# A change to a kernel

A Trainium2 kernel in Tile for eight cores. Each change is traced through the code before it is run; then its result is given, and at the end why.

## The inputs

From the reference program:

~~~python
D_MODEL = 2048
BATCH = 1
SEQ = 256
DEPTH = 1
GRID_W = 64
CTX_LEN = 256
MLA_HEADS = 8
Q_LORA = 512
KV_LORA = 256
NOPE_DIM = 128
ROPE_DIM = 64
V_DIM = 128
QK_DIM = NOPE_DIM + ROPE_DIM
ROPE_THETA = 10000.0
Q_BLOCK = 128
CHUNK = 128
SGU_GROUPS = 8
SGU_WIDTH = 1024
SGU_GROUP_DIM = SGU_WIDTH // SGU_GROUPS
D_FF = ((8 * D_MODEL // 3 + 255) // 256) * 256
N_BRANCH = 2
N_MOD = 6
EPS = 1e-6
OFF_KVC = Q_LORA
OFF_U = OFF_KVC + KV_LORA + ROPE_DIM
OFF_V = OFF_U + SGU_WIDTH
OFF_GATE = OFF_V + SGU_WIDTH
IN_COLS = OFF_GATE + N_BRANCH * D_MODEL
kernel_name = "hybrid_mla_sgu_prefix_dit_block"
_first_inputs = setup_float32
_narrow_inputs = setup_float32
~~~

The reference program's inputs, by name, type and shape, before any split over the cores:

~~~text
x: bfloat16 [1, 256, 2048]
c: bfloat16 [1, 2048]
ctx: bfloat16 [1, 256, 2048]
c_ctx: bfloat16 [2048]
w_mod: bfloat16 [1, 2048, 12288]
b_mod: bfloat16 [1, 12288]
norm1_g: bfloat16 [1, 2048]
w_in: bfloat16 [1, 2048, 6976]
q_norm_g: bfloat16 [1, 512]
kv_norm_g: bfloat16 [1, 256]
w_uq: bfloat16 [1, 512, 1536]
w_ukv: bfloat16 [1, 256, 2048]
qk_norm_q: bfloat16 [1, 192]
qk_norm_k: bfloat16 [1, 192]
sgu_norm_g: bfloat16 [1, 1024]
sgu_norm_b: bfloat16 [1, 1024]
w_spatial: bfloat16 [1, 8, 128, 128]
b_spatial: bfloat16 [1, 8, 128]
w_br_attn: bfloat16 [1, 1024, 2048]
w_br_sgu: bfloat16 [1, 1024, 2048]
w_out: bfloat16 [1, 2048, 2048]
norm2_g: bfloat16 [1, 2048]
w_ffn_in: bfloat16 [1, 2048, 11264]
w_ffn_out: bfloat16 [1, 5632, 2048]
~~~

## The kernel

This version passes the check below. Parts that the changes do not touch are left out, as marked.

~~~python
import contextlib
import ml_dtypes
import numpy as np
from concourse import bass, mybir
F32 = mybir.dt.float32
BF = mybir.dt.bfloat16
ALU = mybir.AluOpType
AF = mybir.ActivationFunctionType
AX = mybir.AxisListType
G8 = [list(range(8))]
EPS = 1e-6
WINDOW = 1100 * 1024
ALL = ("core_a", "core_b", "hbm")
def input_shard_spec():
    return {
        "x": (None, None, ALL),
        "ctx": (None, None, ALL),
        "w_uq": (None, None, ALL),
        "w_ukv": (None, None, ALL),
        "w_spatial": (None, ALL, None, None),
        "b_spatial": (None, ALL, None),
        "sgu_norm_g": (None, ALL),
# ... lines 23 to 55 left out
def kernel(tc, ins, outs):
    nc = tc.nc
    out = outs[0]
    V, S, P, PE = nc.vector, nc.scalar, nc.gpsimd, nc.tensor
# ... lines 60 to 62 left out
    with contextlib.ExitStack() as es:
# ... lines 64 to 69 left out
        def sb(name, shape, dt=BF):
            return pool.tile(shape, dt, name=name)
        def wt(name, shape, offset):
            return wp.tile(shape, BF, name=name, offset=offset)
        cnt = [0]
        def tmp(shape, dt=BF):
            cnt[0] += 1
            return tp.tile(shape, dt, name=f"tmp{cnt[0]}", tag="tmp")
        def mmt(shape, dt=F32):
            cnt[0] += 1
            return pm.tile(shape, dt, name=f"mm{cnt[0]}", tag="mm")
        def smt(shape, dt=F32):
            cnt[0] += 1
            return ps.tile(shape, dt, name=f"sm{cnt[0]}", tag="sm")
        loads = []
        def load(dst, src, nbytes=131072, after=None):
            ins = nc.sync.dma_start(out=dst, in_=src)
            total = nbytes
            dep = mybir.DependencyInfo(mybir.DependencyClass.Sync, mybir.DependencyReason.DATA)
            for name, n in reversed(loads):
                total += n
                if total > WINDOW:
                    tc.add_manual_dep(ins.ins, name, dep, reason="load window")
                    break
            if after is not None:
                tc.add_manual_dep(ins.ins, after.ins.name, dep, reason="behind the exchange")
            loads.append((ins.ins.name, nbytes))
        warm_in = sb("warm_in", [128, 512])
        V.memset(warm_in[:], 0.0)
        def warm(n):
            pw_ = smt([128, 512])
            for _ in range(n):
                PE.matmul(pw_[:], lhsT=warm_in[:, 0:128], rhs=warm_in[:], start=True, stop=True)
        RA, RB, RC, RD = 0, 16384, 45056, 69632
        ss_all = sb("ss_all", [128, 8, 4], F32)
        lrecv = sb("lrecv", [128, 8, 288])
        lat_all = sb("lat_all", [128, 8, 288])
        hx_all = sb("hx_all", [128, 8, 512])
        vs_all = sb("vs_all", [128, 8, 4], F32)
        oT_all = sb("oT_all", [128, 8, 256])
        sT_all = sb("sT_all", [128, 8, 256])
        m_all = sb("m_all", [128, 2, 8, 256])
        y_all = sb("y_all", [128, 2, 8, 260])
        y2_all = sb("y2_all", [128, 2, 8, 1], F32)
        fr = m_all
        fin = hx_all
        vecs = sb("vecs", [25, 128])
        P.memset(vecs[:], 0.0)
        wm_v = ins["w_mod"][0].rearrange("(p j) (i n) -> p j i n", j=16, i=6)
        cT = sb("cT", [128, 2, 16])
# ... lines 120 to 126 left out
        S.dma_start(out=xs[:], in_=ins["x"][0].rearrange("(t p) f -> p t f", p=128))
        S.dma_start(out=cs[:], in_=ins["ctx"][0].rearrange("(t p) f -> p t f", p=128))
        S.dma_start(out=cT[:, 0, :], in_=ins["c"][0].rearrange("(p j) -> p j", p=128))
        S.dma_start(out=cT[:, 1, :], in_=ins["c_ctx"].rearrange("(p j) -> p j", p=128))
        P.dma_start(out=const[:], in_=const_d[:, :])
        for r0, n, w, src in (
            (0, 2, 128, ins["norm1_g"][0].rearrange("(r n) -> r n", n=128)),
            (2, 2, 128, ins["norm2_g"][0].rearrange("(r n) -> r n", n=128)),
# ... lines 135 to 139 left out
        ):
            P.dma_start(out=vecs[r0:r0 + n, 0:w], in_=src)
        wm1 = wt("wm1", [128, 16, 2, 256], RA)
        j0 = 0
        for nj in (4, 4, 4, 2, 2):
            for i in range(2):
# ... lines 146 to 155 left out
        win_v = ins["w_in"][0].rearrange("(j p) n -> p j n", p=128)
        def load_win(c0, n, base, step, jn, after=None, qs=(0, 1, 2, 3)):
            for q in qs:
                load(win[:, q * jn:(q + 1) * jn, c0:c0 + n],
                     win_v[:, q * jn:(q + 1) * jn, bass.ds(pid * step + base, n)], 262144, after)
# ... lines 161 to 171 left out
        ones = sb("ones", [128, 128])
# ... lines 173 to 176 left out
        V.memset(mhalf[:], -0.5)
        def rsqrt_small(dst, src, n):
            P.tensor_tensor(dst, src, mhalf[:, 0:n], op=ALU.pow)
        with tc.collective(
            replica_groups=G8, sems=18,
            shared_outs=[t[:] for t in (ss_all, lrecv, lat_all, hx_all, vs_all, oT_all, sT_all, m_all, y_all, y2_all)],
        ) as cc:
            sems = list(cc.sems)
            def allgather(dst, src, pattern="R p f -> S p R f"):
                sem = sems.pop(0)
                inc = cc.remote_dma_broadcast_einops(dst, src, remote_sem=sem, repeat=pattern)
                trig = cc.last_trigger
                cc.wait_inc(sem, inc, acquire=[dst])
                return trig
            def alltoall(dst, src):
                sem = sems.pop(0)
                inc = cc.remote_dma_broadcast_einops(dst, src, remote_sem=sem, rearrange="R p S f -> S p R f")
                cc.wait_inc(sem, inc, acquire=[dst])
            ss = sb("ss", [128, 4], F32)
            for t in range(2):
# ... lines 197 to 199 left out
            th = sb("th", [128, 2, 16], F32)
# ... lines 201 to 208 left out
            vec = sb("vec", [128, 25], F32)
# ... lines 210 to 225 left out
            pmod = smt([128, 4, 2])
            def mod_part1(js):
                for j in js:
                    for i in range(2):
                        for b in range(2):
                            PE.matmul(pmod[:, 2 * i + b, :], lhsT=wm1[:, j, i, 128 * b:128 * b + 128], rhs=sc[:, j, :],
                                      start=(j == 0 and i == 0 and b == 0), stop=(j == 15), skip_group_check=True)
# ... lines 233 to 319 left out
            V.tensor_copy(lat[:], pls[:])
            trig = allgather(lat_all[:], lat[:])
            load_win(0, 128, 832, 128, 4, trig, (2, 3))
            load(wsp[:], ins["w_spatial"][0, 0], 65536)
            load(bsp[:], ins["b_spatial"][0], 1024)
            load(gsg[:, 0, :], ins["sgu_norm_g"][0:1, :].broadcast_to([128, 128]), 65536)
            load(gsg[:, 1, :], ins["sgu_norm_b"][0:1, :].broadcast_to([128, 128]), 65536)
            load_win(256, 256, 2880, 256, 4)
            load_win(512, 256, 4928, 256, 4)
            def slot(s, n=1):
                return lat_all[:, :, 32 * s:32 * (s + n)].rearrange("p R (s i) -> p s R i", i=32)
            def hchunk(k):
                return hx_all[:, k // 2, 256 * (k % 2):256 * (k % 2) + 256]
            warm(5)
            vg = sb("vg", [128, 2, 128], F32)
            vst = sb("vst", [128, 4], F32)
            for t in range(2):
                pvv = mmt([128, 128])
                for k in range(16):
                    PE.matmul(pvv[:], lhsT=hchunk(k)[:, 128 * t:128 * t + 128], rhs=win[:, k, 128:256],
                              start=(k == 0), stop=(k == 15))
                S.activation(vg[:, t, :], pvv[:], AF.Gelu, accum_out=vst[:, t:t + 1])
            for t in range(2):
                S.activation(tmp([128, 128])[:], vg[:, t, :], AF.Square, accum_out=vst[:, 2 + t:3 + t])
            allgather(vs_all[:], vst[:])
            wba = wt("wba", [128, 8, 256], RC + 16384)
            wbs = wt("wbs", [128, 8, 256], RC + 20480)
            wo = wt("wo", [128, 16, 256], RD)
            wm20 = wt("wm20", [128, 16, 2, 256], RA)
            blocks = {2: wm20[:, :, 0, :], 4: wm20[:, :, 1, :], 3: wt("wm23", [128, 16, 256], RC)[:],
                      5: sb("wm25", [128, 16, 256])[:]}
            def load_mod(i, after=None):
                for q in range(4):
                    load(blocks[i][:, 4 * q:4 * q + 4, :], wm_v[:, 4 * q:4 * q + 4, i, bass.ds(pid * 256, 256)], 262144,
                         after)
            def load_rows(w, nm, nj):
                for q in range(nj // 4):
                    load(w[:, 4 * q:4 * q + 4, :],
                         ins[nm][0].rearrange("(j p) n -> p j n", p=128)[:, 4 * q:4 * q + 4, :], 262144)
            load_rows(wba, "w_br_attn", 8)
            load_rows(wbs, "w_br_sgu", 8)
            load_mod(2)
            load_mod(4)
            load_rows(wo, "w_out", 16)
            gt = sb("gt", [128, 4, 256])
            def gate(b):
                pg = mmt([128, 256])
                for k in range(16):
                    PE.matmul(pg[:], lhsT=win[:, k, 256 + 128 * b:384 + 128 * b], rhs=hchunk(k),
                              start=(k == 0), stop=(k == 15))
                return lambda: S.activation(gt[:, b, :], pg[:], AF.Tanh, scale=0.5)
            def u_part():
                pu = mmt([128, 256])
                for k in range(16):
                    PE.matmul(pu[:], lhsT=win[:, k, 0:128], rhs=hchunk(k), start=(k == 0), stop=(k == 15))
                ug = sb("ug", [128, 256], F32)
                S.activation(ug[:], pu[:], AF.Gelu)
                return ug
            m2 = sb("m2", [128, 8], F32)
            def mod2(i):
                pm2 = smt([128, 2])
                for j in range(16):
                    for b in range(2):
                        PE.matmul(pm2[:, b:b + 1], lhsT=blocks[i][:, j, 128 * b:128 * b + 128],
                                  rhs=sc[:, j, 0:1], start=(j == 0 and b == 0), stop=(j == 15), skip_group_check=True)
                V.tensor_tensor(m2[:, 2 * i - 4:2 * i - 2], pm2[:], vec[:, 13 + 2 * i:15 + 2 * i], op=ALU.add)
            kvl = sb("kvl", [128, 4, 256])
            krl = sb("krl", [128, 256])
            skv = tmp([128, 5, 256])
            sqc = tmp([128, 4, 256])
            V.tensor_copy(kvl[:].rearrange("p s (R i) -> p s R i", i=32), slot(4, 4))
            V.tensor_copy(krl[:].rearrange("p (R i) -> p R i", i=32), slot(8)[:, 0])
            V.tensor_tensor(skv[:, 4, :], krl[:], krl[:], op=ALU.mult)
            V.tensor_tensor(skv[:, 0:4, :], kvl[:], kvl[:], op=ALU.mult)
            pqn = mmt([128, 256])
            pqr = mmt([128, 256])
            for j in range(4):
                PE.matmul(pqn[:], lhsT=wq[:, j, 0:128], rhs=slot(j)[:, 0], start=(j == 0), stop=(j == 3))
            pkv = [mmt([128, 2, 256]) for _ in range(2)]
            for t in range(4):
                for j in range(2):
                    PE.matmul(pkv[t // 2][:, t % 2, :], lhsT=kvl[:, 2 * (t // 2) + j, 128 * (t % 2):128 * (t % 2) + 128],
                              rhs=wkv[:, j, :], start=(t % 2 == 0 and j == 0), stop=(j == 1), skip_group_check=True)
            pst = smt([128, 2, 4])
            for t in range(4):
                c = slice(128 * (t % 2), 128 * (t % 2) + 128)
                PE.matmul(pst[:, 1, t:t + 1], lhsT=skv[:, 4, c], rhs=const[:, 384 + t // 2:385 + t // 2],
                          start=(t == 0), stop=True, skip_group_check=True)
                for j in range(2):
                    PE.matmul(pst[:, 0, t:t + 1], lhsT=skv[:, 2 * (t // 2) + j, c], rhs=ones[:, 0:1],
                              start=False, stop=(j == 1), skip_group_check=True)
            for j in range(4):
                PE.matmul(pqr[:], lhsT=wq[:, j, 128:256], rhs=slot(j)[:, 0], start=(j == 0), stop=(j == 3))
            pkr = mmt([128, 4, 128])
            for t in range(4):
                g = t // 2
                PE.matmul(pkr[:, t, :], lhsT=krl[:, 128 * (t % 2):128 * (t % 2) + 128],
                          rhs=const[:, 128 + 128 * g:256 + 128 * g], start=(t == 0), stop=True, skip_group_check=True)
            s1 = sb("s1", [128, 4], F32)
            for t in range(4):
# ... lines 420 to 496 left out
            for t in range(2):
                c = slice(128 * t, 128 * t + 128)
                sc_ = mmt([128, 512])
                PE.matmul(sc_[:], lhsT=qn[:, c], rhs=kn[:], start=True, stop=False)
                PE.matmul(sc_[:], lhsT=qr[:, c], rhs=kr[:], start=False, stop=True)
                psc.append(sc_)
            pw = smt([128, 128], BF)
            PE.transpose(pw[:], wsp[:], ident)
            gate_done = [gate(0)]
# ... lines 506 to 509 left out
            dg = [sb(f"dg{t}", [128, 128]) for t in range(2)]
            pr = [tmp([128, 512]) for t in range(2)]
            for t in range(2):
                V.reduce_max(mx[t][:], psc[t][:], axis=AX.X)
                V.scalar_tensor_tensor(nb[t][:], mx[t][:], -1.0, rq[:, t:t + 1], op0=ALU.mult, op1=ALU.mult)
                S.activation(pr[t][:], psc[t][:], AF.Exp, scale=rq[:, t:t + 1], bias=nb[t][:, 0:1],
                             accum_out=sm[t][:, 0:1])
            vs = sb("vs", [128, 4], F32)
            V.reduce_sum(vs[:], vs_all[:].rearrange("p r f -> p f r"), axis=AX.X)
            mu = sb("mu", [128, 2], F32)
            V.tensor_scalar_mul(mu[:], vs[:, 0:2], 1.0 / 1024)
            var = sb("var", [128, 2], F32)
            mu2 = sb("mu2", [128, 2], F32)
            V.tensor_tensor(mu2[:], mu[:], mu[:], op=ALU.mult)
            V.scalar_tensor_tensor(var[:], vs[:, 2:4], 1.0 / 1024, mu2[:], op0=ALU.mult, op1=ALU.subtract)
            V.tensor_scalar(var[:], var[:], 0.0, EPS, op0=ALU.max, op1=ALU.add)
            rstd = sb("rstd", [128, 2], F32)
            rsqrt_small(rstd[:], var[:], 2)
            ppt = []
            for t in range(2):
                V.reciprocal(rs[t][:], sm[t][:])
                V.tensor_scalar_mul(dg[t][:], ident, rs[t][:, 0:1])
                p_ = mmt([128, 4, 128])
                for kb in range(4):
                    PE.matmul(p_[:, kb, :], lhsT=pr[t][:, 128 * kb:128 * kb + 128], rhs=dg[t][:], start=(kb == 0),
                              stop=True, skip_group_check=True)
                ppt.append(p_)
            S.copy(pT[:, :, 0:128], ppt[0][:])
            V.tensor_copy(pT[:, :, 128:256], ppt[1][:])
            wsT = sb("wsT", [128, 128])
            S.copy(wsT[:], pw[:])
            gate_done[0]()
            po = mmt([128, 256])
            for t in range(2):
                c = slice(128 * t, 128 * t + 128)
                for kb in range(4):
                    PE.matmul(po[:, c], lhsT=vv[:, kb, :], rhs=pT[:, kb, c], start=(t == 0 and kb == 0), stop=(kb == 3),
                              skip_group_check=True)
            oT = sb("oT", [128, 256])
            V.tensor_copy(oT[:], po[:])
            allgather(oT_all[:], oT[:])
            vn = sb("vn", [128, 2, 128])
            vh = tmp([128, 2, 128], F32)
            for t in range(2):
                V.tensor_scalar(vh[:, t, :], vg[:, t, :], mu[:, t:t + 1], rstd[:, t:t + 1], op0=ALU.subtract, op1=ALU.mult)
            for t in range(2):
                V.tensor_tensor(vh[:, t, :], vh[:, t, :], gsg[:, 0, :], op=ALU.mult)
            for t in range(2):
                V.tensor_tensor(vn[:, t, :], vh[:, t, :], gsg[:, 1, :], op=ALU.add)
            gate(1)()
            pmx = mmt([128, 256])
            for t in range(2):
                c = slice(128 * t, 128 * t + 128)
                PE.matmul(pmx[:, c], lhsT=vn[:, t, :], rhs=wsT[:], start=(t == 0), stop=False, skip_group_check=True)
                PE.matmul(pmx[:, c], lhsT=ones[0:1, :], rhs=bsp[0:1, :], start=False, stop=True, skip_group_check=True)
            sT = sb("sT", [128, 256])
            V.tensor_tensor(sT[:], pmx[:], ug[:], op=ALU.mult)
            allgather(sT_all[:], sT[:])
            gate(2)()
            gate(3)()
            mT = sb("mT", [128, 2, 2, 128])
            xn = sb("xn", [128, 2, 256], F32)
            y = sb("y", [128, 2, 2, 130])
            V.memset(y[:, :, :, 128:130], 0.0)
            pbr = []
            for w, src in ((wba, oT_all), (wbs, sT_all)):
                for th in range(2):
                    c = slice(128 * th, 128 * th + 128)
                    dst = mmt([128, 2, 128])
                    for b in range(2):
                        for hh in range(8):
                            PE.matmul(dst[:, b, :], lhsT=w[:, hh, 128 * b:128 * b + 128], rhs=src[:, hh, c],
                                      start=(b == 0 and hh == 0), stop=(hh == 7), skip_group_check=True)
                    pbr.append(dst)
            for th in range(2):
                c = slice(128 * th, 128 * th + 128)
                pa, pb = pbr[th], pbr[2 + th]
                ma = tmp([128, 2, 128], F32)
                mb = tmp([128, 2, 128], F32)
                V.scalar_tensor_tensor(ma[:], gt[:, 0:2, c], 1.0, pa[:], op0=ALU.add, op1=ALU.mult)
                V.scalar_tensor_tensor(mb[:], gt[:, 2:4, c], 1.0, pb[:], op0=ALU.add, op1=ALU.mult)
                V.tensor_tensor(mT[:, th], ma[:], mb[:], op=ALU.add)
                trig = allgather(m_all[:, th], mT[:, th].rearrange("p b t -> p (b t)"))
                if th == 0:
                    load_mod(3, trig)
                    wfi = wt("wfi", [128, 16, 1408], RA)
                    wfi_v = ins["w_ffn_in"][0].rearrange("(j p) n -> p j n", p=128)
                    wfo = wt("wfo", [128, 6, 2048], RC)
                    def load_ffn(q0, q1, after):
                        for c0, n, jn, qs in ((0, 256, 4, q0), (256, 448, 2, q1)):
                            for q in qs:
                                for hf in range(2):
                                    load(wfi[:, jn * q:jn * q + jn, 704 * hf + c0:704 * hf + c0 + n],
                                         wfi_v[:, jn * q:jn * q + jn, bass.ds(pid * 704 + 5632 * hf + c0, n)],
                                         256 * n * jn, after)
                        if q1:
                            for j in range(6):
                                n = 128 if j < 5 else 64
                                for hf in range(2):
                                    load(wfo[0:n, j, 1024 * hf:1024 * hf + 1024],
                                         ins["w_ffn_out"][0, 128 * j:128 * j + n, 1024 * hf:1024 * hf + 1024], 2048 * n)
                            load_mod(5)
                    load_ffn(range(1), (), None)
            mod2(2)
            mod2(4)
            g1h = sb("g1h", [128, 2], F32)
            V.tensor_scalar_mul(g1h[:], m2[:, 0:2], 0.5)
            A2 = sb("A2", [128, 2], F32)
            V.scalar_tensor_tensor(A2[:], m2[:, 4:6], 1.0, vec[:, 2:4], op0=ALU.add, op1=ALU.mult)
            warm(4)
            r2 = sb("r2", [128, 2, 128], F32)
            for th in range(2):
                c = slice(128 * th, 128 * th + 128)
                sq2 = tmp([128, 2, 128])
                pw_ = mmt([128, 2, 128])
                for b in range(2):
                    for k in range(16):
                        PE.matmul(pw_[:, b, :], lhsT=wo[:, k, 128 * b:128 * b + 128],
                                  rhs=m_all[:, th, k // 2, 128 * (k % 2):128 * (k % 2) + 128],
                                  start=(b == 0 and k == 0), stop=(k == 15), skip_group_check=True)
                if th == 1:
                    mod2(3)
                    V.tensor_copy(y[:, 1, :, 128], m2[:, 2:4])
                for b in range(2):
                    V.scalar_tensor_tensor(xn[:, b, c], pw_[:, b, :], g1h[:, b:b + 1], xT[:, b, c], op0=ALU.mult,
                                           op1=ALU.add)
                    if b == 0:
                        S.activation(y[:, th, b, 0:128], xn[:, b, c], AF.Copy, scale=A2[:, b:b + 1])
                    else:
                        V.tensor_scalar_mul(y[:, th, b, 0:128], xn[:, b, c], A2[:, b:b + 1])
                trig = allgather(y_all[:, th], y[:, th].rearrange("p b t -> p (b t)"))
                if th == 0:
                    load_ffn(range(1, 4), range(8), trig)
                S.activation(sq2[:], xn[:, :, c], AF.Square)
                p2 = smt([128, 1])
                for b in range(2):
                    PE.matmul(p2[:], lhsT=sq2[:, b, :], rhs=ones[:, 0:1], start=(b == 0), stop=(b == 1))
                s2 = sb(f"s2{th}", [128, 1], F32)
                V.tensor_copy(s2[:], p2[:])
                allgather(y2_all[:, th], s2[:])
            S.activation(tmp([128, 1], F32)[:], mhalf[:, 0:1], AF.Silu)
            xnt = sb("xnt", [128, 2, 256], F32)
            for t in range(2):
                px = smt([128, 256])
                for b in range(2):
                    PE.transpose(px[:, 128 * b:128 * b + 128], xn[:, b, 128 * t:128 * t + 128], ident32[:])
                S.copy(xnt[:, t, :], px[:])
            warm(6)
            w5 = sb("w5", [128, 16, 128])
            act = sb("act", [128, 6, 256])
            V.memset(act[64:128, 5, :], 0.0)
            shc = sb("shc", [128, 12], F32)
            def norm2(th):
                r2c = sb(f"r2c{th}", [128, 1], F32)
                V.reduce_sum(r2c[:], y2_all[:, th].rearrange("p r f -> p (r f)"), axis=AX.X)
                V.tensor_scalar(r2c[:], r2c[:], 1.0 / 2048, EPS, op0=ALU.mult, op1=ALU.add)
                rsqrt_small(r2c[:], r2c[:], 1)
                dr = tmp([128, 128], F32)
                V.tensor_scalar_mul(dr[:], ident32[:], r2c[:, 0:1])
                pr2 = smt([128, 128])
                PE.matmul(pr2[:], lhsT=ones32[:], rhs=dr[:], start=True, stop=True)
                V.tensor_copy(r2[:, th, :], pr2[:])
            def w_a(j, k):
                return wfi[:, k, 128 * j:128 * j + 128]
            def w_b(j, k):
                return wfi[:, k, 704 + 128 * j:832 + 128 * j]
            def w_t(j, k):
                return w5[:, k, :]
            def ffn_in(cols, th):
                N = 128 + th
                per = 4 - th
                banks, views = [], []
                for g in range(0, len(cols), per):
                    n = min(per, len(cols) - g)
                    bank = mmt([128, n, N])
                    views += [bank[:, e, :] for e in range(n)]
                for k in range(16):
                    rhs = y_all[:, th, k // 2, 130 * (k % 2):130 * (k % 2) + N]
                    for e, (w, j) in enumerate(cols):
                        PE.matmul(views[e], lhsT=w(j, k), rhs=rhs, start=(k == 0 and e % per == 0), stop=(k == 15),
                                  skip_group_check=True)
                return views
            def shifts(j, a_, b_):
                n = 128 if j < 5 else 64
                V.tensor_copy(shc[0:n, 2 * j:2 * j + 1], a_[:, 128:129])
                V.tensor_copy(shc[0:n, 2 * j + 1:2 * j + 2], b_[:, 128:129])
            def swiglu(j, th, a_, b_):
                c = slice(128 * th, 128 * th + 128)
                n = 128 if j < 5 else 64
                lo = 128 - n
                ta = tmp([n, 128], F32)
                V.tensor_tensor(ta[:], a_[:, 0:128], r2[0:n, th, :], op=ALU.mult)
                sa = tmp([n, 128], F32)
                S.activation(sa[:], ta[:], AF.Silu, bias=shc[0:n, 2 * j:2 * j + 1])
                tb = tmp([n, 128], F32)
                V.tensor_tensor(tb[:], b_[:, 0:128], r2[lo:lo + n, th, :], op=ALU.mult)
                V.scalar_tensor_tensor(act[0:n, j, c], tb[:], shc[0:n, 2 * j + 1:2 * j + 2], sa[:],
                                       op0=ALU.add, op1=ALU.mult)
            def pairs(views, js):
                return [(j, views[2 * e], views[2 * e + 1]) if j < 5 else (j, views[2 * e][0:64], views[2 * e][64:128])
                        for e, j in enumerate(js)]
            cols0 = [(w, j) for j in (0, 1) for w in (w_a, w_b)]
            cols1 = [(w, j) for j in (2, 3, 4) for w in (w_a, w_b)] + [(w_t, 5)]
            v00 = pairs(ffn_in(cols0, 0), (0, 1))
            norm2(0)
            v01 = pairs(ffn_in(cols0, 1), (0, 1))
            norm2(1)
            for p in v01:
                shifts(*p)
            for (j, a_, b_), (_, a1, b1) in zip(v00, v01):
                swiglu(j, 0, a_, b_)
                swiglu(j, 1, a1, b1)
            for q in range(8):
                for hf in range(2):
                    P.tensor_copy(w5[:, 2 * q:2 * q + 2, 64 * hf:64 * hf + 64],
                                  wfi[:, 2 * q:2 * q + 2, 704 * hf + 640:704 * hf + 704])
            v11 = pairs(ffn_in(cols1, 1), (2, 3, 4, 5))
            v10 = pairs(ffn_in(cols1, 0), (2, 3, 4, 5))
            P.memset(wfo[64:128, 5, :], 0.0)
            for p in v11:
                shifts(*p)
            for (j, a_, b_) in v11:
                swiglu(j, 1, a_, b_)
            for (j, a_, b_) in v10:
                swiglu(j, 0, a_, b_)
            pP = wt("pP", [128, 2, 2048], RD)
            fo = sb("fo", [128, 2, 256])
            fin_v = fin[:].rearrange("p r (t f) -> p t r f", t=2)
            g2r = sb("g2r", [128, 256], F32)
            def ffn_out(t, q):
                pf = mmt([128, 512])
                for j in range(6):
                    PE.matmul(pf[:], lhsT=act[:, j, 128 * t:128 * t + 128], rhs=wfo[:, j, 512 * q:512 * q + 512],
                              start=(j == 0), stop=(j == 5))
                if q % 2 == 0:
                    V.tensor_copy(pP[:, t, 512 * q:512 * q + 512], pf[:])
                else:
                    S.copy(pP[:, t, 512 * q:512 * q + 512], pf[:])
                if q == 3:
                    alltoall(fr[:, t], pP[:, t, :].rearrange("p (S f) -> p S f", S=8))
            def g2_row():
                mod2(5)
                dg2 = tmp([128, 2, 128], F32)
                for b in range(2):
                    V.tensor_scalar_mul(dg2[:, b, :], ident32[:], m2[:, 6 + b:7 + b])
                pg2 = smt([128, 256])
                for b in range(2):
                    PE.matmul(pg2[:, 128 * b:128 * b + 128], lhsT=ones32[:], rhs=dg2[:, b, :], start=(b == 0),
                              stop=True, skip_group_check=True)
                V.tensor_copy(g2r[:], pg2[:])
            def finish(t):
                pz = smt([128, 256])
                for r in range(8):
                    PE.matmul(pz[:], lhsT=ident, rhs=fr[:, t, r, :], start=(r == 0), stop=(r == 7))
                gg = tmp([128, 256], F32)
                V.tensor_tensor(gg[:], pz[:], g2r[:], op=ALU.mult)
                V.tensor_tensor(fo[:, t, :], gg[:], xnt[:, t, :], op=ALU.add)
                allgather(fin_v[:, t], fo[:, t, :])
                nc.sync.dma_start(out=out[0, 128 * t:128 * t + 128, :].rearrange("p (r f) -> p r f", r=8),
                                  in_=fin_v[:, t])
            for q in range(4):
                ffn_out(1, q)
            g2_row()
            for q in range(2):
                ffn_out(0, q)
            finish(1)
            for q in range(2, 4):
                ffn_out(0, q)
            warm(9)
            finish(0)
~~~

## The check

Each version is built for the chip and then run in the instruction-level simulator with its race detector on. The run must end, and the outputs must be finite and agree with the reference within bounds. A version can fail by a data race, a semaphore race, a deadlock, NaN or inf, wrong values, a read of memory that it has not written, or a refusal by the build. The simulator fills memory that was never written with NaN and refuses most reads of bytes that still belong to an earlier tile. Tile gives a tile its slot at its first write; tiles of one tag take their slots in the order in which the code first writes them, while other ready work may be reordered; a deadlock over slots is found when the kernel is built.

## Change 1, to the kernel above

~~~diff
--- before.py
+++ after.py
@@ -109,8 +109,8 @@
         oT_all = sb("oT_all", [128, 8, 256])
         sT_all = sb("sT_all", [128, 8, 256])
         m_all = sb("m_all", [128, 2, 8, 256])
-        y_all = sb("y_all", [128, 2, 8, 260])
-        y2_all = sb("y2_all", [128, 2, 8, 1], F32)
+        y_all = sb("y_all", [128, 2, 8, 264])
+        y2_all = sb("y2_all", [128, 8, 1], F32)
         fr = m_all
         fin = hx_all
         vecs = sb("vecs", [25, 128])
@@ -348,19 +348,20 @@
             wm20 = wt("wm20", [128, 16, 2, 256], RA)
             blocks = {2: wm20[:, :, 0, :], 4: wm20[:, :, 1, :], 3: wt("wm23", [128, 16, 256], RC)[:],
                       5: sb("wm25", [128, 16, 256])[:]}
-            def load_mod(i, after=None):
-                for q in range(4):
+            def load_mod(i, after=None, qs=range(4)):
+                for q in qs:
                     load(blocks[i][:, 4 * q:4 * q + 4, :], wm_v[:, 4 * q:4 * q + 4, i, bass.ds(pid * 256, 256)], 262144,
                          after)
             def load_rows(w, nm, nj):
                 for q in range(nj // 4):
                     load(w[:, 4 * q:4 * q + 4, :],
                          ins[nm][0].rearrange("(j p) n -> p j n", p=128)[:, 4 * q:4 * q + 4, :], 262144)
+            load_mod(2)
+            load_mod(4)
             load_rows(wba, "w_br_attn", 8)
             load_rows(wbs, "w_br_sgu", 8)
-            load_mod(2)
-            load_mod(4)
             load_rows(wo, "w_out", 16)
+            load_mod(3, None, range(1))
             gt = sb("gt", [128, 4, 256])
             def gate(b):
                 pg = mmt([128, 256])
@@ -376,13 +377,15 @@
                 S.activation(ug[:], pu[:], AF.Gelu)
                 return ug
             m2 = sb("m2", [128, 8], F32)
-            def mod2(i):
-                pm2 = smt([128, 2])
-                for j in range(16):
+            def mod2(i, j0=0, j1=16, pm2=None):
+                pm2 = pm2 or smt([128, 2])
+                for j in range(j0, j1):
                     for b in range(2):
                         PE.matmul(pm2[:, b:b + 1], lhsT=blocks[i][:, j, 128 * b:128 * b + 128],
                                   rhs=sc[:, j, 0:1], start=(j == 0 and b == 0), stop=(j == 15), skip_group_check=True)
-                V.tensor_tensor(m2[:, 2 * i - 4:2 * i - 2], pm2[:], vec[:, 13 + 2 * i:15 + 2 * i], op=ALU.add)
+                if j1 == 16:
+                    V.tensor_tensor(m2[:, 2 * i - 4:2 * i - 2], pm2[:], vec[:, 13 + 2 * i:15 + 2 * i], op=ALU.add)
+                return pm2
             kvl = sb("kvl", [128, 4, 256])
             krl = sb("krl", [128, 256])
             skv = tmp([128, 5, 256])
@@ -526,6 +529,7 @@
             rstd = sb("rstd", [128, 2], F32)
             rsqrt_small(rstd[:], var[:], 2)
             ppt = []
+            pm2 = mod2(2, 0, 12)
             for t in range(2):
                 V.reciprocal(rs[t][:], sm[t][:])
                 V.tensor_scalar_mul(dg[t][:], ident, rs[t][:, 0:1])
@@ -539,6 +543,7 @@
             wsT = sb("wsT", [128, 128])
             S.copy(wsT[:], pw[:])
             gate_done[0]()
+            mod2(2, 12, 16, pm2)
             po = mmt([128, 256])
             for t in range(2):
                 c = slice(128 * t, 128 * t + 128)
@@ -569,21 +574,19 @@
             gate(3)()
             mT = sb("mT", [128, 2, 2, 128])
             xn = sb("xn", [128, 2, 256], F32)
-            y = sb("y", [128, 2, 2, 130])
-            V.memset(y[:, :, :, 128:130], 0.0)
-            pbr = []
-            for w, src in ((wba, oT_all), (wbs, sT_all)):
-                for th in range(2):
-                    c = slice(128 * th, 128 * th + 128)
+            y = sb("y", [128, 2, 2, 132])
+            V.memset(y[:, :, :, 128:132], 0.0)
+            for th in range(2):
+                c = slice(128 * th, 128 * th + 128)
+                pbr = []
+                for w, src in ((wba, oT_all), (wbs, sT_all)):
                     dst = mmt([128, 2, 128])
                     for b in range(2):
                         for hh in range(8):
                             PE.matmul(dst[:, b, :], lhsT=w[:, hh, 128 * b:128 * b + 128], rhs=src[:, hh, c],
                                       start=(b == 0 and hh == 0), stop=(hh == 7), skip_group_check=True)
                     pbr.append(dst)
-            for th in range(2):
-                c = slice(128 * th, 128 * th + 128)
-                pa, pb = pbr[th], pbr[2 + th]
+                pa, pb = pbr
                 ma = tmp([128, 2, 128], F32)
                 mb = tmp([128, 2, 128], F32)
                 V.scalar_tensor_tensor(ma[:], gt[:, 0:2, c], 1.0, pa[:], op0=ALU.add, op1=ALU.mult)
@@ -591,7 +594,7 @@
                 V.tensor_tensor(mT[:, th], ma[:], mb[:], op=ALU.add)
                 trig = allgather(m_all[:, th], mT[:, th].rearrange("p b t -> p (b t)"))
                 if th == 0:
-                    load_mod(3, trig)
+                    load_mod(3, trig, range(1, 4))
                     wfi = wt("wfi", [128, 16, 1408], RA)
                     wfi_v = ins["w_ffn_in"][0].rearrange("(j p) n -> p j n", p=128)
                     wfo = wt("wfo", [128, 6, 2048], RC)
@@ -610,17 +613,19 @@
                                          ins["w_ffn_out"][0, 128 * j:128 * j + n, 1024 * hf:1024 * hf + 1024], 2048 * n)
                             load_mod(5)
                     load_ffn(range(1), (), None)
-            mod2(2)
             mod2(4)
             g1h = sb("g1h", [128, 2], F32)
             V.tensor_scalar_mul(g1h[:], m2[:, 0:2], 0.5)
             A2 = sb("A2", [128, 2], F32)
             V.scalar_tensor_tensor(A2[:], m2[:, 4:6], 1.0, vec[:, 2:4], op0=ALU.add, op1=ALU.mult)
-            warm(4)
             r2 = sb("r2", [128, 2, 128], F32)
+            def sumsq(sq):
+                p2 = smt([128, 1])
+                for b in range(2):
+                    PE.matmul(p2[:], lhsT=sq[:, b, :], rhs=ones[:, 0:1], start=(b == 0), stop=(b == 1))
+                return p2
             for th in range(2):
                 c = slice(128 * th, 128 * th + 128)
-                sq2 = tmp([128, 2, 128])
                 pw_ = mmt([128, 2, 128])
                 for b in range(2):
                     for k in range(16):
@@ -628,7 +633,9 @@
                                   rhs=m_all[:, th, k // 2, 128 * (k % 2):128 * (k % 2) + 128],
                                   start=(b == 0 and k == 0), stop=(k == 15), skip_group_check=True)
                 if th == 1:
+                    p2 = sumsq(sq2)
                     mod2(3)
+                    V.tensor_copy(y[:, 1, 0, 130:132].bitcast(F32), p2[:])
                     V.tensor_copy(y[:, 1, :, 128], m2[:, 2:4])
                 for b in range(2):
                     V.scalar_tensor_tensor(xn[:, b, c], pw_[:, b, :], g1h[:, b:b + 1], xT[:, b, c], op0=ALU.mult,
@@ -640,98 +647,125 @@
                 trig = allgather(y_all[:, th], y[:, th].rearrange("p b t -> p (b t)"))
                 if th == 0:
                     load_ffn(range(1, 4), range(8), trig)
+                sq2 = tmp([128, 2, 128])
                 S.activation(sq2[:], xn[:, :, c], AF.Square)
-                p2 = smt([128, 1])
-                for b in range(2):
-                    PE.matmul(p2[:], lhsT=sq2[:, b, :], rhs=ones[:, 0:1], start=(b == 0), stop=(b == 1))
-                s2 = sb(f"s2{th}", [128, 1], F32)
-                V.tensor_copy(s2[:], p2[:])
-                allgather(y2_all[:, th], s2[:])
             S.activation(tmp([128, 1], F32)[:], mhalf[:, 0:1], AF.Silu)
             xnt = sb("xnt", [128, 2, 256], F32)
-            for t in range(2):
+            def transpose_xn(t):
                 px = smt([128, 256])
                 for b in range(2):
                     PE.transpose(px[:, 128 * b:128 * b + 128], xn[:, b, 128 * t:128 * t + 128], ident32[:])
                 S.copy(xnt[:, t, :], px[:])
-            warm(6)
             w5 = sb("w5", [128, 16, 128])
             act = sb("act", [128, 6, 256])
             V.memset(act[64:128, 5, :], 0.0)
-            shc = sb("shc", [128, 12], F32)
             def norm2(th):
                 r2c = sb(f"r2c{th}", [128, 1], F32)
-                V.reduce_sum(r2c[:], y2_all[:, th].rearrange("p r f -> p (r f)"), axis=AX.X)
+                src = y_all[:, 1, :, 130:132].bitcast(F32) if th == 0 else y2_all[:]
+                V.reduce_sum(r2c[:], src.rearrange("p r f -> p (r f)"), axis=AX.X)
                 V.tensor_scalar(r2c[:], r2c[:], 1.0 / 2048, EPS, op0=ALU.mult, op1=ALU.add)
                 rsqrt_small(r2c[:], r2c[:], 1)
                 dr = tmp([128, 128], F32)
                 V.tensor_scalar_mul(dr[:], ident32[:], r2c[:, 0:1])
                 pr2 = smt([128, 128])
                 PE.matmul(pr2[:], lhsT=ones32[:], rhs=dr[:], start=True, stop=True)
-                V.tensor_copy(r2[:, th, :], pr2[:])
+                S.copy(r2[:, th, :], pr2[:])
             def w_a(j, k):
                 return wfi[:, k, 128 * j:128 * j + 128]
             def w_b(j, k):
                 return wfi[:, k, 704 + 128 * j:832 + 128 * j]
             def w_t(j, k):
                 return w5[:, k, :]
-            def ffn_in(cols, th):
-                N = 128 + th
-                per = 4 - th
-                banks, views = [], []
-                for g in range(0, len(cols), per):
-                    n = min(per, len(cols) - g)
-                    bank = mmt([128, n, N])
-                    views += [bank[:, e, :] for e in range(n)]
-                for k in range(16):
-                    rhs = y_all[:, th, k // 2, 130 * (k % 2):130 * (k % 2) + N]
-                    for e, (w, j) in enumerate(cols):
-                        PE.matmul(views[e], lhsT=w(j, k), rhs=rhs, start=(k == 0 and e % per == 0), stop=(k == 15),
-                                  skip_group_check=True)
-                return views
-            def shifts(j, a_, b_):
-                n = 128 if j < 5 else 64
-                V.tensor_copy(shc[0:n, 2 * j:2 * j + 1], a_[:, 128:129])
-                V.tensor_copy(shc[0:n, 2 * j + 1:2 * j + 2], b_[:, 128:129])
-            def swiglu(j, th, a_, b_):
-                c = slice(128 * th, 128 * th + 128)
-                n = 128 if j < 5 else 64
-                lo = 128 - n
-                ta = tmp([n, 128], F32)
-                V.tensor_tensor(ta[:], a_[:, 0:128], r2[0:n, th, :], op=ALU.mult)
-                sa = tmp([n, 128], F32)
-                S.activation(sa[:], ta[:], AF.Silu, bias=shc[0:n, 2 * j:2 * j + 1])
-                tb = tmp([n, 128], F32)
-                V.tensor_tensor(tb[:], b_[:, 0:128], r2[lo:lo + n, th, :], op=ALU.mult)
-                V.scalar_tensor_tensor(act[0:n, j, c], tb[:], shc[0:n, 2 * j + 1:2 * j + 2], sa[:],
-                                       op0=ALU.add, op1=ALU.mult)
-            def pairs(views, js):
-                return [(j, views[2 * e], views[2 * e + 1]) if j < 5 else (j, views[2 * e][0:64], views[2 * e][64:128])
-                        for e, j in enumerate(js)]
+            class Block:
+                def __init__(self, cols, th):
+                    self.cols, self.th, self.N, self.per = cols, th, 128 + th, 4 - th
+                    self.banks = []
+                    for g in range(0, len(cols), self.per):
+                        self.banks.append(mmt([128, min(self.per, len(cols) - g), self.N]))
+                def view(self, e):
+                    return self.banks[e // self.per][:, e % self.per, :]
+                def run(self, k0, k1):
+                    for k in range(k0, k1):
+                        rhs = y_all[:, self.th, k // 2, 132 * (k % 2):132 * (k % 2) + self.N]
+                        for e, (w, j) in enumerate(self.cols):
+                            PE.matmul(self.view(e), lhsT=w(j, k), rhs=rhs, start=(k == 0 and e % self.per == 0),
+                                      stop=(k == 15), skip_group_check=True)
+                def evict(self, sh):
+                    self.sh, self.out, th = sh, [], self.th
+                    for g, bank in enumerate(self.banks):
+                        n = bank.shape[1]
+                        if th == 1:
+                            V.tensor_copy(sh[:, self.per * g:self.per * g + n], bank[:, :, 128])
+                        o = tmp([128, n, 128], F32)
+                        V.tensor_tensor(o[:], bank[:, :, 0:128], r2[:, th:th + 1, :].broadcast_to([128, n, 128]),
+                                        op=ALU.mult)
+                        self.out.append(o)
+                def act(self):
+                    th = self.th
+                    c = slice(128 * th, 128 * th + 128)
+                    pend = []
+                    for e in range(0, len(self.cols), 2):
+                        j = self.cols[e][1]
+                        tl = lambda q: self.out[q // self.per][:, q % self.per, :]
+                        if j < 5:
+                            n, a, b, sa_, sb_ = 128, tl(e), tl(e + 1), self.sh[:, e:e + 1], self.sh[:, e + 1:e + 2]
+                        else:
+                            n = 64
+                            a, sa_ = tl(e)[0:64], self.sh[0:64, e:e + 1]
+                            if th == 1:
+                                V.tensor_copy(self.sh[0:64, e + 1:e + 2], self.sh[64:128, e:e + 1])
+                            bt = tmp([64, 128], F32)
+                            V.tensor_copy(bt[:], tl(e)[64:128])
+                            b, sb_ = bt[:], self.sh[0:64, e + 1:e + 2]
+                        sa = tmp([n, 128], F32)
+                        S.activation(sa[:], a, AF.Silu, bias=sa_)
+                        pend.append((act[0:n, j, c], b, sb_, sa))
+                    for dst, b, sb_, sa in pend:
+                        V.scalar_tensor_tensor(dst, b, sb_, sa[:], op0=ALU.add, op1=ALU.mult)
             cols0 = [(w, j) for j in (0, 1) for w in (w_a, w_b)]
             cols1 = [(w, j) for j in (2, 3, 4) for w in (w_a, w_b)] + [(w_t, 5)]
-            v00 = pairs(ffn_in(cols0, 0), (0, 1))
+            sh0 = sb("sh0", [128, 8], F32)
+            sh1 = sb("sh1", [128, 8], F32)
+            def s2():
+                p2 = sumsq(sq2)
+                t_ = sb("s21", [128, 1], F32)
+                V.tensor_copy(t_[:], p2[:])
+                return t_[:]
+            B00 = Block(cols0, 0)
+            B00.run(0, 6)
+            allgather(y2_all[:], s2())
+            transpose_xn(0)
+            transpose_xn(1)
+            B00.run(6, 12)
+            B01 = Block(cols0, 1)
+            B01.run(0, 12)
             norm2(0)
-            v01 = pairs(ffn_in(cols0, 1), (0, 1))
-            norm2(1)
-            for p in v01:
-                shifts(*p)
-            for (j, a_, b_), (_, a1, b1) in zip(v00, v01):
-                swiglu(j, 0, a_, b_)
-                swiglu(j, 1, a1, b1)
+            B00.run(12, 16)
+            B01.run(12, 16)
             for q in range(8):
                 for hf in range(2):
                     P.tensor_copy(w5[:, 2 * q:2 * q + 2, 64 * hf:64 * hf + 64],
                                   wfi[:, 2 * q:2 * q + 2, 704 * hf + 640:704 * hf + 704])
-            v11 = pairs(ffn_in(cols1, 1), (2, 3, 4, 5))
-            v10 = pairs(ffn_in(cols1, 0), (2, 3, 4, 5))
+            B00.evict(sh0)
+            B11 = Block(cols1, 1)
+            B11.run(0, 2)
+            norm2(1)
+            B01.evict(sh0)
+            B11.run(2, 4)
+            B10 = Block(cols1, 0)
+            B10.run(0, 4)
+            B01.act()
+            B00.sh = sh0
+            B00.act()
+            B11.run(4, 12)
+            B10.run(4, 8)
+            B11.run(12, 16)
             P.memset(wfo[64:128, 5, :], 0.0)
-            for p in v11:
-                shifts(*p)
-            for (j, a_, b_) in v11:
-                swiglu(j, 1, a_, b_)
-            for (j, a_, b_) in v10:
-                swiglu(j, 0, a_, b_)
+            B11.evict(sh1)
+            B11.act()
+            B10.run(8, 16)
+            B10.evict(sh1)
+            B10.act()
             pP = wt("pP", [128, 2, 2048], RD)
             fo = sb("fo", [128, 2, 256])
             fin_v = fin[:].rearrange("p r (t f) -> p t r f", t=2)
@@ -767,8 +801,14 @@
                 allgather(fin_v[:, t], fo[:, t, :])
                 nc.sync.dma_start(out=out[0, 128 * t:128 * t + 128, :].rearrange("p (r f) -> p r f", r=8),
                                   in_=fin_v[:, t])
-            for q in range(4):
-                ffn_out(1, q)
+            pfs = [mmt([128, 512]) for _ in range(3)]
+            for j in range(6):
+                for q in range(3):
+                    PE.matmul(pfs[q][:], lhsT=act[:, j, 128:256], rhs=wfo[:, j, 512 * q:512 * q + 512],
+                              start=(j == 0), stop=(j == 5))
+            for q in range(3):
+                (S.copy if q % 2 else V.tensor_copy)(pP[:, 1, 512 * q:512 * q + 512], pfs[q][:])
+            ffn_out(1, 3)
             g2_row()
             for q in range(2):
                 ffn_out(0, q)
~~~

### Trace

1. The diff, in order.
 - `y_all` becomes [128,2,8,264] and `y2_all` becomes [128,8,1].
 - `load_mod` gains `qs`; blocks 2 and 4 load before `wba`; quarter 0 of block 3 loads early, after `wo`.
 - `mod2` can be split over `j`. Block 2 now runs as (0,12) and (12,16) inside attention, in one "sm" bank.
 - `y` becomes [128,2,2,132] and its memset covers 128:132.
 - The branch loop is nested by `th`, so two "mm" banks replace four.
 - Quarters 1 to 3 of block 3 load behind `trig`; `warm(4)` and `warm(6)` go.
 - The half-0 sum of squares travels in columns 130:132 of `y[:,1,0]`; the half-1 sum uses `y2_all`.
 - `norm2` reads the new places and copies by ScalarE.
 - Class `Block` replaces `ffn_in`, `shifts`, `swiglu` and `pairs`; `sh0` and `sh1` replace `shc`.
 - The first three output quarters use three banks in one loop over `j`.

2. Packed sum, addresses. `y[:, 1, 0, 130:132].bitcast(F32)` starts at element 264+130=394, byte 788, a multiple of 4, and has shape [128,1] like `p2[:]`. On the receiver, core R's row of `y_all[:,1]` starts at element 2112+264R. Its 130:132 is the b=0 tail, and every such element index is even. The float32 row step is 132 words. The sender's flattened (b t) gives b=0 at 0:132 and b=1 at 132:264, which agrees.

3. Who writes those bytes? The memset zeroes 128:132 for both halves and both b. In trip th=1 the order is `p2 = sumsq(sq2)`, `mod2(3)`, the copy of `p2`, the copy to column 128, then the `y` data, then `allgather(y_all[:, 1], ...)`. `sq2` in that `sumsq` still names trip 0's tile, because the rebind `sq2 = tmp(...)` stands at the end of the trip. Half 0's sum is therefore the one sent, and `norm2(0)` reads it. At the end `sq2` names half 1, which `s2()` reduces into `y2_all` for `norm2(1)`.

4. Do matmuls see the packed words? `rhs` is `132 * (k % 2)` plus N, with N 128 or 129: columns 0:129 and 132:261. Columns 130:131 are skipped. Could the float32 low half, seen as bf16, look like NaN while the DMA copies it? Some of the 1024 values can have such a pattern. No arithmetic reads them as bf16, and the only later reader is the float32 view in `norm2`. Output values are unaffected. Whether the simulator tests copied bf16 bits for finiteness is not printed; this is left as a risk.

5. `src.rearrange("p r f -> p (r f)")` for th=0 merges r (step 132, count 8) with f (count 1). With a count of one the merged pattern is a single step of 132. Whether the builder's rearrange accepts that is not shown; a legal single pattern exists.

6. Semaphores. One `y2_all` exchange fewer means one pop fewer from 18, so the list cannot run dry. `norm2(0)` reads `y_all[:,1]` behind `acquire=[dst]` of that exchange. All cores issue y(0), y(1), y2 in the same order, and y2's source needs only local `xn`. No circular wait appears.

7. Remote write over `m_all` by `alltoall(fr[:, t], ...)`. It needs `act` for half t, hence `y_all[:,t]` from every core. Each core's `y` follows its own `pw_` matmuls that read `m_all[:,t]`. Half 1 goes first and needs `y(1)` from all. The order carries through the semaphores.

8. Split `mod2(2)`. `pw` is live in "sm" until `S.copy(wsT[:], pw[:])`, and `pm2` is added: two live tiles. No other `smt` lies between the two parts. `pm2` start occurs at j=0, b=0 only; the b=1 column then overwrites because its bit is clear, as the Trainium skill's page on PSUM states for disjoint columns of one bank. Parts 0..11 and 12..15 cover 16 rows; the add runs only at `j1 == 16`. The passing code's `pmod` is another tile held open while other work goes on. The "sm" count is in omitted lines. The later pair `p2` and `pm2` in trip 1 also needs two.

9. Loads. `wm20` is RA..16384, `wm23` is 45056..53248, `wba` starts at 61440, `wbs` ends at 69632 and `wo` starts there: disjoint. The early quarter of `wm23` may wait for an older tile at RC whose readers (omitted) come later in the code. Those readers would depend only on loads issued before it, since the next sync-queue load is the `trig` one, far later. `mod2(3)` reads all four quarters, 0 early and 1..3 later. `wfi` (0..45056) waits for `mod2(4)` on `wm20`, whose loads are earlier. `wfo` waits for `mod2(3)`, which needs no `wfi` or `wfo`. No cycle.

10. "mm" slots of the blocks. Banks: B00 one (4×128), B01 two (3 and 1 of 129), B11 three (3, 3, 1), B10 two (4, 3). First writes come in that order. When B11 starts, B00's `evict` stands earlier and needs `r2[:,0]`, which depends on no B11 matmul. When B10 starts, B01 has been evicted, behind `norm2(1)`. At most B01+B11=5 or B11+B10=5 banks are required. The passing code holds `pqn`, `pqr`, two `pkv` and `pkr` open in its printed order, also five. `pfs` then takes three after B11 is evicted.

11. "tmp" slots. `B00.o`, two of `B01.o`, then `sa`: three held plus one working tile. In `B11.act`, three `o` tiles stay, with `sa`, `sa`, `sa`, `bt`, `sa`: eight if nothing is freed early. Must all eight coexist? The first `scalar_tensor_tensor` needs only `sa` of e=0 and its `o`, but it is written behind the `bt` copy, so in written order seven tiles are held by then. So up to eight slots may be needed; `o` of earlier banks frees too. The pool size is omitted. Each tile is at most 2048 bytes, below `skv` at 2560.

12. Block indices. B11, e=0..6: banks e//3, starts at e=0,3,6, one start per bank. `evict` writes `sh[:,0:3]`, `3:6`, `6:7`. The tail copies `sh[64:128,6]` into `sh[0:64,7]`, then `bt` from `tl(6)[64:128]`. B10 (per 4) uses e=6 in out[1] index 2, and reads `sh1` columns written by B11. B00 uses `sh0` set by `B01.evict`; `B00.sh = sh0`. Each k range covers 0..16: B11 0-2,2-4,4-12,12-16; B10 0-4,4-8,8-16; B00 0-6,6-12,12-16; B01 0-12,12-16.

13. Operands. `tensor_tensor` takes one PSUM and one SBUF input, within the rule of at most one PSUM tensor input. `r2` is equal on all partitions, so the tail rows 64:128 scale correctly. `scalar_tensor_tensor` inputs all start at partition 0. `act[0:n, j, c]` inside the method resolves to the outer tile, since class scope is not visible there. `w5` is written before `B11.run(0, 2)`.

14. `pfs`: `j` outer over three separate banks, start at j=0 and stop at j=5; the evictions write `pP[:,1]` 0:1536 and `ffn_out(1, 3)` writes the rest before its `alltoall`. Space growth is about 64 bytes net.

15. Weighing: no certain fault was found. The open risks are the NaN-like bf16 bits in transit, the strided merge, and the omitted slot counts. The riskiest new access is `y_all[:, 1, :, 130:132]` in `norm2(0)`, closed by the `p2` copy before the half-1 exchange and by `acquire=[dst]`. The forecast is that the version passes.

Verdict before the run: it passes the check (chance of passing: 77 in 100).

### Result

The version produced NaN or inf.

~~~text
concourse.bass_interp.WorkerFailure: Worker process crashed during simulation: 3 (exit code 1), 4 (exit code 1)
Worker 3 raised bass_rust.NonfiniteError: y_870 has 1 nan elements, 0.002959280303030303%
(The other workers' errors are in this exception's `raised`, and on stderr.)
~~~

## Trying a fix

Step 4's open risk is the fault. Half of `y` holds 128 × 264 = 33792 bf16 elements; one is 0.00296%. The float32 sum `bitcast` into 130:132 left a NaN-patterned low half in worker 3's exchange source. The repair packs two finite bf16 numbers, high part and remainder.

~~~diff
--- before.py
+++ after.py
@@ -636,5 +636,6 @@
                     p2 = sumsq(sq2)
                     mod2(3)
-                    V.tensor_copy(y[:, 1, 0, 130:132].bitcast(F32), p2[:])
+                    V.tensor_copy(y[:, 1, 0, 130:131], p2[:])
+                    V.tensor_tensor(y[:, 1, 0, 131:132], p2[:], y[:, 1, 0, 130:131], op=ALU.subtract)
                     V.tensor_copy(y[:, 1, :, 128], m2[:, 2:4])
                 for b in range(2):
@@ -662,6 +663,10 @@
             def norm2(th):
                 r2c = sb(f"r2c{th}", [128, 1], F32)
-                src = y_all[:, 1, :, 130:132].bitcast(F32) if th == 0 else y2_all[:]
-                V.reduce_sum(r2c[:], src.rearrange("p r f -> p (r f)"), axis=AX.X)
+                if th == 0:
+                    hl = sb("hl", [128, 2], F32)
+                    V.reduce_sum(hl[:], y_all[:, 1, :, 130:132].rearrange("p r f -> p f r"), axis=AX.X)
+                    V.tensor_tensor(r2c[:], hl[:, 0:1], hl[:, 1:2], op=ALU.add)
+                else:
+                    V.reduce_sum(r2c[:], y2_all[:].rearrange("p r f -> p (r f)"), axis=AX.X)
                 V.tensor_scalar(r2c[:], r2c[:], 1.0 / 2048, EPS, op0=ALU.mult, op1=ALU.add)
                 rsqrt_small(r2c[:], r2c[:], 1)
~~~

Columns 130 and 131 now hold a rounded sum and its small remainder, both finite for a finite sum, and `norm2(0)` adds both parts over eight cores in float32. About sixteen significant bits remain, ample for a mean square. The exchange and its order stay. New risks are the 8-byte `hl` tile and the subtraction with one PSUM and one bf16 input; both look small. Omitted slot counts could still hide a second fault. Chance of passing: 82 in 100.

The patched version passed the check.

The run confirms that finite words in columns 130 and 131 pass the check with the rest of the change kept; the patched version was not run on a chip. The patch cures the fault in the data sent, since both words are now ordinary bf16 numbers, and adds no cross-core order. It gives up the full float32 width of the half-0 sum, and it costs a subtraction before the send, an addition in `norm2(0)` and the small tile `hl`. The half-1 sum stays in float32 tiles, and the printed code shows no other bitcast to mend.

## Why change 1 failed

The rule is that in the simulator a value that a plain send reads must be finite in the dtype in which it is read. It is drawn from the message, which counts bf16 elements of `y`, and from the repair. A float32's low half is arbitrary mantissa bits: about 1 pattern in 256 reads as bf16 NaN or inf. Before the change each sum went through its own float32 tiles, `s2` and `y2_all`.

On a chip the send moves the bits unchanged between bf16 tiles, matmuls skip columns 130:132 and `norm2` reads them as float32, so only the checker objects.

The trace in hindsight. Step 4 reached the fault and let it go. It answered "No arithmetic reads them as bf16" and left open whether a plain copy is examined, although the check printed above lists NaN or inf as a failure apart from wrong values. It also called the float32 view in `norm2` the only later reader, although the send itself reads the tile `y` as bf16.

The odds were also never worked out: 8 cores × 128 partitions give 1024 low halves, and at 1 in 256 about four hits are expected, so the fault was nearly certain to show. Step 15 listed it among open risks, named the read in `norm2(0)` as the riskiest new access although the send of the same words comes first, and still forecast a pass.

Step 14's "about 64 bytes net" is a miscount. Before any padding, `y_all` grows by 128 bytes per partition, `y` by 16 and the shift tiles by 16, while `y2_all` loses 32 and the half-0 `s2` tile loses 4: 124 net. Step 5's doubt about the merge closes, since the failing version was built and ran; the patched version no longer uses that merge. The patched version's pass also shows that the slot counts left open in steps 8, 10 and 11 suffice.

To carry over. When a change packs float32 values into a bf16 tile through `bitcast`, check every later read of that tile as bf16, plain sends included, and count how many low halves can have an all-ones exponent under a simulator that rejects non-finite values.
